# A change to a kernel

A Trainium2 kernel in raw Bass. Each change is traced through the code before it is run; then its result is given, and at the end why.

## The inputs

From the reference program:

~~~python
D_MODEL = 1024
BATCH = 1
SEQ = 256
DEPTH = 1
CHUNK = 64
EPS = 1e-6
GLA_HEADS = 4
GLA_DK = D_MODEL // 2
GLA_DV = D_MODEL
GLA_HK = GLA_DK // GLA_HEADS
GLA_HV = GLA_DV // GLA_HEADS
GLA_GATE_RANK = 16
GLA_GATE_NORMALIZER = 16.0
SSM_EXPAND = 2
SSM_DINNER = SSM_EXPAND * D_MODEL
SSM_HEADDIM = 64
SSM_HEADS = SSM_DINNER // SSM_HEADDIM
SSM_GROUPS = 8
SSM_HPG = SSM_HEADS // SSM_GROUPS
SSM_DSTATE = 128
SSM_CONV = 4
SSM_CONV_DIM = SSM_DINNER + 2 * SSM_GROUPS * SSM_DSTATE
MOE_GROUPS = 4
MOE_EPG = 8
MOE_EXPERTS = MOE_GROUPS * MOE_EPG
MOE_TOPK = 2
MOE_DFF = 256
N_BRANCH = 2
N_MOD = 6
IN_SIZES = (GLA_DK, GLA_DK, GLA_DV, GLA_DV, GLA_GATE_RANK, SSM_DINNER, SSM_CONV_DIM, SSM_HEADS, N_BRANCH * D_MODEL)
D_IN = GLA_DK + GLA_DK + GLA_DV + GLA_DV + GLA_GATE_RANK + SSM_DINNER + SSM_CONV_DIM + SSM_HEADS + N_BRANCH * D_MODEL
kernel_name = 'hybrid_gla_ssd_hmoe_adaln'
~~~

The reference program's inputs, by name, type and shape:

~~~text
x: float32 [1, 256, 1024]
c: float32 [1, 1024]
ada_w: float32 [1, 1024, 6144]
ada_b: float32 [1, 6144]
norm1_g: float32 [1, 1024]
w_in: float32 [1, 1024, 11312]
gla_w_gk2: float32 [1, 16, 512]
gla_b_gk: float32 [1, 512]
gla_norm_g: float32 [1, 256]
conv_w: float32 [1, 4, 4096]
conv_b: float32 [1, 4096]
dt_bias: float32 [1, 32]
a_log: float32 [1, 32]
d_skip: float32 [1, 32]
ssm_norm_g: float32 [1, 2048]
w_oa: float32 [1, 1024, 1024]
w_ob: float32 [1, 2048, 1024]
w_out: float32 [1, 1024, 1024]
norm2_g: float32 [1, 1024]
router_group_w: float32 [1, 1024, 4]
router_group_b: float32 [1, 4]
router_expert_w: float32 [1, 1024, 32]
router_expert_b: float32 [1, 32]
expert_w1: float32 [1, 4, 8, 1024, 256]
expert_w3: float32 [1, 4, 8, 1024, 256]
expert_w2: float32 [1, 4, 8, 256, 1024]
final_norm_g: float32 [1024]
~~~

## The kernel

This version passes the check below. Parts that the changes do not touch are left out, as marked.

~~~python
from contextlib import ExitStack
import concourse.bass as bass
from concourse import mybir
F32, I32 = mybir.dt.float32, mybir.dt.int32
ALU = mybir.AluOpType
ACT = mybir.ActivationFunctionType
AX_X = mybir.AxisListType.X
P = 128
T = 256
TT = T // P
D = 1024
KD = D // P
CH = 64
NC = T // CH
EPS = 1e-6
GH, HK, HV, RANK = 4, 128, 256, 16
SH, SP_, SG, NS = 32, 64, 8, 128
DI = SH * SP_
# ... lines 19 to 25 stand in the diff
               ("dt", SH), ("gate", 2 * D)):
    OFF[_n] = _at
# ... lines 28 to 33 left out
CHUNKS = ([("ada", i) for i in range(4)] + [("xbc", i) for i in range(8)] + [("k", 0), ("q", 0), ("v", 0), ("v", 1)]
# ... lines 35 to 40 left out
MIX = ["cols", "modA"] + [("xT", i) for i in range(4)] + ["small"]
# ... lines 42 to 44 left out
MIX += [("arow", 0, j) for j in range(4)] + [("arow", 1, j) for j in range(4)] + [("cb", 0), ("cb", 1)]
MIX += [("gU", c, hp) for c in range(NC) for hp in range(2)] + [("gO", t, hp) for t in range(TT) for hp in range(2)]
# ... lines 47 to 54 stand in the diff
          router_expert_b, expert_w1, expert_w3, expert_w2, final_norm_g, out):
    with ExitStack() as ctx:
        def sb(name, *dims):
            return ctx.enter_context(nc.sbuf_tensor(name, [P, *dims], F32))
        def sem(name):
            return ctx.enter_context(nc.semaphore(name))
        ring = sb("ring", SLOTS, KD, CW)
        x_sb = sb("x_sb", TT, D)
        hT = sb("hT", KD, T)
        r_k = sb("r_k", 1024)
        r_q = sb("r_q", 1024)
        r_v = sb("r_v", 2048)
# ... lines 67 to 69 left out
        r_bt = sb("r_bt", 2048)
        r_ct = sb("r_ct", 2048)
        r_btm = sb("r_btm", 2048)
        r_lm = sb("r_lm", 4096)
        r_st = sb("r_st", 4096)
        r_pv = sb("r_pv", 3, 512)
        def view(region, pattern, **kw):
            return region[:].rearrange(pattern, **kw)
# ... lines 78 to 88 left out
        xsT = r_lm[:, 2048:4096].rearrange("p (b a t) -> p b a t", b=2, a=4)
# ... lines 90 to 95 stand in the diff
        gsuf_e = r_pv[:, 2, :]
# ... lines 97 to 101 left out
        obT = view(r_lm, "p (m t) -> p m t", m=2 * KD)
# ... lines 103 to 119 stand in the diff
        gk_ls = g_sb[:, 1]
        gk_ls = gk_ls.rearrange("p (t d) -> p t d", t=TT)
# ... lines 122 to 128 stand in the diff
            late[name] = r_btm[:, at:at + size]
            if len(dims) > 1:
                letters = "abc"[:len(dims)]
# ... lines 132 to 145 stand in the diff
        w_down = sb("w_down", 8)
# ... lines 147 to 149 left out
        mod = sb("mod", 48)
        st = sb("st", 16)
        dtb = sb("dtb", 5, TT, SH)
        dt, dA, acum, eacum, dend = (dtb[:, i] for i in range(5))
# ... lines 154 to 168 stand in the diff
        s_dve = sem("s_dve_chain")
        s_act = sem("s_act_chain")
# ... lines 171 to 183 stand in the diff
            return ps[4 + n % 4], 4 + n % 4, n // 4
        def mix_wait(eng, name):
            bank, b, turn = mix(name)
            eng.wait_ge(bank_full[b], turn + 1)
            return bank
        def mix_used(name):
            return bank_free[mix(name)[1]]
        def mix_taken(eng, name):
            _, b, turn = mix(name)
            eng.wait_ge(bank_free[b], turn + 1)
# ... lines 194 to 202 left out
        def unit_taken(eng, name, half):
            _, b, turn = unit(name, half)
            eng.wait_ge(bank_free[b], turn + 1)
        def chunk_used(eng, n):
            kind, i = CHUNKS[n]
            if kind == "ada":
                eng.wait_ge(ada_used, i + 1)
            elif kind == "ob" and i % 2 == 0:
# ... lines 211 to 216 stand in the diff
            return ap.rearrange("p (h q) -> p h q", q=SP_)
# ... lines 218 to 223 stand in the diff
                return w_ob[0, (i % 2) * D:(i % 2 + 1) * D, (i // 2) * CW:(i // 2 + 1) * CW].rearrange(
# ... lines 225 to 228 left out
        def _(sp):
            rowsA = conv_w[0].rearrange("w (t p) -> (w t) p", p=P)
            sp.dma_start(stackA, rowsA).then_inc(s_stack, 16)
            at = 0
# ... lines 233 to 258 left out
            w3v = expert_w3[0].rearrange("g e (k p) f -> (g e) p k f", p=P)
            w2v = expert_w2[0].rearrange("g e (k p) d -> (g e) p k d", p=P)
            for i in range(8):
                mix_taken(sp, ("obT", i))
            def expert(e, u):
                s = (base + u) % SLOTS
                sp.dma_start(ring[:, s, :, 0:FF], w1v[e]).then_inc(slot_full[s], 16)
                sp.dma_start(ring[:, s, :, FF:2 * FF], w3v[e]).then_inc(slot_full[s], 16)
                sp.dma_start(w2_slot[u], w2v[e]).then_inc(w2_full[u], 16)
            for u in range(4):
                chunk_used(sp, base - SLOTS + u)
# ... lines 270 to 278 stand in the diff
            sp.wait_ge(out_done, 16 * TT)
        @block.gpsimd
        def _(pool):
            n = [0]
            def link(ins):
                n[0] += 1
                ins.then_inc(s_pool, 1)
                pool.wait_ge(s_pool, n[0])
            nc.gpsimd.memset(ones[:], 1.0)
# ... lines 288 to 293 stand in the diff
                link(nc.gpsimd.affine_select(out=m, in_=m, compare_op=ALU.is_ge, fill=0.0, base=0,
                                             pattern=[[-CH, 2], [0, w]], channel_multiplier=1))
                link(nc.gpsimd.affine_select(out=m, in_=m, compare_op=ALU.is_ge, fill=0.0, base=CH - 1,
                                             pattern=[[CH, 2], [0, w]], channel_multiplier=-1))
            link(nc.gpsimd.affine_select(out=upto[:], in_=same[:], compare_op=ALU.is_ge, fill=0.0, base=0,
# ... lines 299 to 304 stand in the diff
            pool.wait_ge(eac_done, 1)
# ... lines 306 to 309 left out
            for j in range(4):
# ... lines 311 to 314 left out
                if j >= 2:
                    for t in range(TT):
                        mix_wait(pool, ("diag", j - 2, t))
                    mix_wait(pool, ("U", j - 2, 2))
                src = xs[:, :, j * 512:(j + 1) * 512]
                for t in range(TT):
                    h = slice(8 * j, 8 * j + 8)
                    link(nc.gpsimd.tensor_tensor(heads(xdt[:, b, t]), heads(src[:, t]), over(dt[:, t, h], SP_), ALU.mult))
                    nc.gpsimd.tensor_tensor(heads(xdd[:, b, t]), heads(xdt[:, b, t]), over(dend[:, t, h], SP_),
# ... lines 324 to 331 stand in the diff
            def link(ins):
                n[0] += 1
                ins.then_inc(s_act, 1)
                act.wait_ge(s_act, n[0])
# ... lines 336 to 452 left out
            for i in range(8):
                bank = mix_wait(act, ("obT", i))
# ... lines 455 to 457 left out
                ins.then_inc(mix_used(("obT", i)), 1)
            for t in range(TT):
                unit_taken(act, ("out", 1), t)
            for t in range(TT):
# ... lines 462 to 480 stand in the diff
        @block.vector
        def _(dve):
            n = [0]
            def link(ins):
                n[0] += 1
                ins.then_inc(s_dve, 1)
                dve.wait_ge(s_dve, n[0])
            def rstd(ap, width):
                n_el = ap.free_size()
                m, y, s = (newton[:, i, 0:n_el] for i in range(3))
                if len(ap.shape) == 3:
                    m, y, s = (v.rearrange("p (a b) -> p a b", a=ap.shape[1]) for v in (m, y, s))
                link(nc.vector.tensor_scalar(m, ap, 1.0 / width, EPS, ALU.mult, ALU.add))
                link(nc.vector.tensor_scalar(s.bitcast(I32), m.bitcast(I32), 1, None, ALU.logical_shift_right))
                link(nc.vector.tensor_scalar(y.bitcast(I32), s.bitcast(I32), -1.0, float(0x5F3759DF), ALU.mult, ALU.add))
                for step in range(3):
                    link(nc.vector.tensor_tensor(s, y, y, ALU.mult))
                    link(nc.vector.scalar_tensor_tensor(s, s, -0.5, m, ALU.mult, ALU.mult))
                    link(nc.vector.scalar_tensor_tensor(y if step < 2 else ap, s, 1.5, y, ALU.add, ALU.mult))
# ... lines 500 to 575 left out
            for t in range(TT):
# ... lines 577 to 585 left out
                for j in range(4):
                    bank = mix_wait(dve, ("arow", t, j))
                    ins = nc.vector.tensor_tensor(M[:, t, 8 * j:8 * j + 8], bank[:].rearrange("p (h s) -> p h s", s=CH),
                                                  over(acum[:, t, 8 * j:8 * j + 8], CH), ALU.subtract)
                    ins.then_inc(mix_used(("arow", t, j)), 1)
            for t in range(TT):
                bank = mix_wait(dve, ("cb", t))
                dve.wait_ge(L_done, t + 1)
# ... lines 594 to 599 stand in the diff
                    bank = mix_wait(dve, ("gU", c_, hp))
# ... lines 601 to 655 left out
            dve.wait_ge(y_sq, TT * SG)
            rstd(sss[:, 0], 256)
            for t in range(TT):
# ... lines 659 to 661 left out
                ins.then_inc(ob_done, 1)
            bank = mix_wait(dve, "modB")
            link(nc.vector.tensor_tensor(mod[:, 16:48], bank[:, 0:32], col("ada_b", 16, 32), ALU.add))
# ... lines 665 to 679 stand in the diff
                    unit_taken(dve, ("gate", i), h)
# ... lines 681 to 695 left out
            for i in range(2):
                for t in range(TT):
# ... lines 698 to 702 left out
                    unit_taken(dve, ("out", i), t)
# ... lines 704 to 717 stand in the diff
                                    rb.unsqueeze(1).to_broadcast([P, TT, 36]), ALU.add).then_inc(mix_used("router"), 1)
            mix_taken(dve, "router")
            R = [rt[:, i] for i in range(24)]
            def pick(dst, vals, top, w, tmp):
                link(nc.vector.tensor_tensor(tmp[:, :, 0:w], vals, top.to_broadcast([P, TT, w]), ALU.is_equal))
                link(nc.vector.tensor_tensor(tmp[:, :, 0:w], tmp[:, :, 0:w],
                                             w_down[:, 0:w].unsqueeze(1).to_broadcast([P, TT, w]), ALU.mult))
                link(nc.vector.reduce_max(R[23][:, :, 0:1], tmp[:, :, 0:w], AX_X))
                link(nc.vector.tensor_tensor(dst, tmp[:, :, 0:w], R[23][:, :, 0:1].to_broadcast([P, TT, w]), ALU.is_equal))
# ... lines 727 to 739 left out
            nc.vector.tensor_copy(R[12][:, :, 0:1], R[11][:, :, 0:1]).then_inc(rt_in2, 1)
            pick(R[13], R[10], R[11][:, :, 0:1], EG, R[14])
            dve.wait_ge(rt_e, 1)
            link(nc.vector.reduce_sum(R[15][:, :, 0:1], R[0][:, :, 0:4], AX_X))
            dve.wait_ge(rt_e2, 1)
            link(nc.vector.tensor_scalar(R[16][:, :, 0:1], R[12][:, :, 0:1], 1.0, None, ALU.add))
# ... lines 746 to 784 stand in the diff
        def _(pe):
            def begin(name):
                bank, b, turn = mix(name)
                if turn:
                    pe.wait_ge(bank_free[b], turn)
                return bank
            def full(name):
                return bank_full[mix(name)[1]]
# ... lines 793 to 795 left out
            def mm(o, l, r, start=True, stop=True):
                return nc.tensor.matmul(o, l, r, start=start, stop=stop)
# ... lines 798 to 838 left out
            def transposed(name, pieces, rows=P):
                bank = begin(name)
                at = 0
                for src in pieces:
                    ins = nc.tensor.transpose(bank[:, at:at + P], src, ident[:])
                    at += P
                ins.then_inc(full(name), 1)
# ... lines 846 to 980 left out
            for i in range(4):
# ... lines 982 to 991 left out
                if i == 3:
                    pe.wait_ge(ob_done, TT)
                    for m in range(8):
# ... lines 995 to 1001 stand in the diff
            for i in range(4):
# ... lines 1003 to 1008 left out
            for i in range(2):
                n0, n1 = CHUNK_AT["ob", 2 * i], CHUNK_AT["ob", 2 * i + 1]
                w = [load_wait(n0), load_wait(n1)]
                for half in range(2):
                    bank, b, turn = unit(("ob", i), half)
                    pe.wait_ge(bank_free[b], turn)
                    for a in range(2):
                        m = 2 * half + a
                        for k in range(2 * KD):
                            ins = mm(bank[:, a * T:(a + 1) * T], w[k // KD][:, k % KD, m * P:(m + 1) * P], obT[:, k],
                                     k == 0, k == 2 * KD - 1)
                            if half == 1 and a == 1 and k == KD - 1:
                                ins.then_inc(ob_used, 1)
# ... lines 1022 to 1027 left out
            for i in range(2):
                n = CHUNK_AT["out", i]
# ... lines 1030 to 1036 stand in the diff
            bank = begin("router")
            for t in range(TT):
# ... lines 1039 to 1088 stand in the diff
def kernel(**inputs):
# ... lines 1090 to 1102 left out
~~~

## The check

Each version is built for the chip and then run in the instruction-level simulator with its race detector on. The run must end, and the outputs must be finite and agree with the reference within bounds. A version can fail by a data race, a semaphore race, a deadlock, NaN or inf, wrong values, a read of memory that it has not written, or a refusal by the build. The simulator fills memory that was never written with NaN and refuses most reads of bytes that still belong to an earlier tile.

## Change 1, to the kernel above

~~~diff
--- before.py
+++ after.py
@@ -19,7 +19,8 @@
 CONV_CH, TAPS = DI + 2 * SG * NS, 4
 E, EG, FF = 32, 8, 256
 SLOTS, CW = 4, 512
-W2S = 4
+W = 64
+JOBS = 2 * T // W
 OFF = {}
 _at = 0
 for _n, _w in (("q", 512), ("k", 512), ("v", 1024), ("g", 1024), ("gk", RANK), ("z", DI), ("xbc", CONV_CH),
@@ -47,8 +48,8 @@
 for _j in range(4):
     MIX += [("U", _j, c) for c in range(3)] + [("off", _j, 0), ("off", _j, 1), ("diag", _j, 0), ("diag", _j, 1)]
 MIX += [("oaT", i) for i in range(4)] + [("obT", i) for i in range(8)]
-MIX += ["modB"] + [("gtb", w, h) for w in range(2) for h in range(2)]
-MIX += [("x2T", i) for i in range(4)] + ["router"]
+MIX += ["modB"] + [("gtb", w, h) for w in range(4) for h in range(2)]
+MIX += [("x2T", i) for i in range(4)] + ["router", "pos"]
 MIX_AT = {n: i for i, n in enumerate(MIX)}
 def trunk(nc, x, c, ada_w, ada_b, norm1_g, w_in, gla_w_gk2, gla_b_gk, gla_norm_g, conv_w, conv_b, dt_bias, a_log,
           d_skip, ssm_norm_g, w_oa, w_ob, w_out, norm2_g, router_group_w, router_group_b, router_expert_w,
@@ -90,6 +91,7 @@
         M = view(r_lm, "p (t h s) -> p t h s", t=TT, h=SH)
         rhsL = r_st[:, 0:2048].rearrange("p (h s) -> p h s", h=SH)
         gla_st = view(r_st, "p (c h v) -> p c h v", c=NC, h=GH)
+        zeros = r_st[:, 2048:2048 + D]
         gateT = view(r_st, "p (m t) -> p m t", m=2 * KD)
         gk_abs = r_pv[:, 0, :]
         gk_sp = r_pv[:, 1, :]
@@ -103,17 +105,21 @@
         mT = view(r_bt, "p (m t) -> p m t", m=KD)
         gt1b = view(r_k, "p d -> p d")
         gt2b = view(r_q, "p d -> p d")
+        s2b, sh2b = r_ct[:, 0:D], r_ct[:, D:2 * D]
         diag = r_pv[:, 0:2, :]
         m_tmp = r_pv[:, 2, :]
-        x2n = view(r_v, "p (t d) -> p t d", t=TT)
+        h2 = view(r_v, "p (t d) -> p t d", t=TT)
         w2z = view(r_z, "p (b k d) -> p b k d", b=2, k=2)
         w2x = view(r_xs, "p (b k d) -> p b k d", b=2, k=2)
         w2_slot = [w2z[:, 0], w2z[:, 1], w2x[:, 0], w2x[:, 1]]
-        fng = r_ct[:, 0:1024]
-        hid_s, hid_p, hid_w = r_lm[:, 0:512], r_lm[:, 512:1024], r_lm[:, 1024:1024 + T]
-        moe_dg = r_lm[:, 1536:2048].rearrange("p (b t q) -> p b t q", b=2, t=TT) if False else r_lm[:, 3072:3584].rearrange(
-            "p (b t q) -> p b t q", b=2, t=TT)
-        hid = r_lm[:, 2048:3072].rearrange("p (b f t) -> p b f t", b=2, f=2)
+        fng = r_k[:, 0:D]
+        sq_d = r_bt[:, 0:D]
+        pickS = r_bt[:, D:D + 2 * TT * 2 * W].rearrange("p (b t e r) -> p b t e r", b=2, t=TT, e=2)
+        hsel = r_lm[:, 0:2 * KD * 2 * W].rearrange("p (b k e r) -> p b k e r", b=2, k=KD, e=2)
+        hid_s = r_lm[:, 2048:2048 + 4 * W].rearrange("p (b f) -> p b f", b=2)
+        hid = r_lm[:, 2304:2304 + 4 * W].rearrange("p (b f) -> p b f", b=2)
+        y_row = r_st[0:W, 0:2 * D].rearrange("p (b d) -> p b d", b=2)
+        y_two = view(r_lm, "p (t c d) -> p t c d", t=TT, c=2)
         stackA, stackB = r_z[:, 2048:2176], r_z[:, 2176:2304]
         wsm = r_z[:, 2304:2304 + KD * (RANK + SH)].rearrange("p (k n) -> p k n", k=KD)
         gkT, wgk2 = r_z[0:RANK + 1, 2688:2688 + T], r_z[0:RANK + 1, 2944:2944 + 512]
@@ -122,7 +128,9 @@
         late = {}
         at = 0
         for name, dims in (("wr", (KD, 36)), ("rb", (36,)), ("lg", (TT, 36)), ("rt", (24, TT, 8)), ("rt4", (TT, 4, EG)),
-                           ("comb", (TT, E))):
+                           ("mask", (TT, E)), ("rank1", (TT, E)), ("ohG", (2 * TT, E)), ("ohx", (2 * TT, E)),
+                           ("cnt", (4, E)), ("jv", (6, JOBS)), ("jp", (TT, JOBS)),
+                           ("ix", (8, 2 * TT)), ("ints", (16,))):
             size = 1
             for d in dims:
                 size *= d
@@ -132,14 +140,20 @@
                 late[name] = late[name].rearrange("p (" + " ".join(letters) + ") -> p " + " ".join(letters),
                                                   **dict(zip(letters, dims)))
             at += size
-        wr, rb, lg, rt, rt4, comb = (late[k] for k in ("wr", "rb", "lg", "rt", "rt4", "comb"))
+        wr, rb, lg, rt, rt4, mask, rank1, ohG, ohx, cnt, jv, jp, ix = (late[k] for k in (
+            "wr", "rb", "lg", "rt", "rt4", "mask", "rank1", "ohG", "ohx", "cnt", "jv", "jp", "ix"))
+        jt = hT[:].rearrange("p k t -> p (k t)")[:, 0:3 * JOBS * E].rearrange("p (a b) -> p a b", b=E)
+        jobs_i = late["ints"][:, 0:JOBS + 1].bitcast(I32)
+        rows_i = late["ints"][:, 12:16].bitcast(I32)
         sq = sb("sq", 256)
         newton = sb("newton", 3, 16)
-        sq_d = r_ct[:, 1024:2048]
         ident = sb("ident", P)
         same = sb("same", P)
         upto = sb("upto", P)
         after = sb("after", P)
+        earlier = sb("earlier", P)
+        count = sb("count", W + 1)
+        count0, count1 = count[:, 0:W], count[:, 1:W + 1]
         upto1 = sb("upto1", CH)
         inch = sb("inch", 2, P)
         ones = sb("ones", P)
@@ -154,15 +168,21 @@
         dt_abs = sb("dt_abs", TT, SH)
         cdec = sb("cdec", NC, SH)
         gdec = sb("gdec", GH, NC)
-        gss = sb("gss", 2, TT, GH)
-        sss = sb("sss", 2, TT, SG)
+        gss = sb("gss", 1, TT, GH)
+        sss = sb("sss", 1, TT, SG)
         ps = [ctx.enter_context(nc.psum_tensor(f"ps{i}", [P, 512], F32)) for i in range(8)]
         slot_full = [sem(f"slot_full{i}") for i in range(SLOTS)]
-        slot_free = [sem(f"slot_free{i}") for i in range(SLOTS)]
         bank_full = [sem(f"bank_full{i}") for i in range(8)]
         bank_free = [sem(f"bank_free{i}") for i in range(8)]
-        w2_full = [sem(f"w2_full{i}") for i in range(W2S)]
-        w2_free = [sem(f"w2_free{i}") for i in range(W2S)]
+        w2_full, up_full, silu_up, hid_ok, down_full, y_lo, y_hi, y_stored = (
+            [sem(f"{n}{i}") for i in range(4)] for n in ("w2_full", "up_full", "silu_up", "hid_ok", "down_full", "y_lo",
+                                                         "y_hi", "y_stored"))
+        pick_ok, sel_full, sel_taken = ([sem(f"{n}{i}") for i in range(2)] for n in ("pick_ok", "sel_full", "sel_taken"))
+        (jobs_ok, x_free, x_loaded, x_pick, x_sel, x_taken, x_up, x_silu, x_hid, x_down, x_lo, x_hi, x_stored, moe_done,
+         rows_ok, y_sum, rows_zeroed) = (sem(n) for n in (
+            "jobs_ok x_free x_loaded x_pick x_sel x_taken x_up x_silu x_hid x_down x_lo x_hi x_stored moe_done "
+            "rows_ok y_sum rows_zeroed").split())
+        y_two_ok = [sem(f"y_two_ok{t}") for t in range(TT)]
         s_stack, s_x, s_small, s_rows, s_wr, s_fng = (sem(n) for n in ("s_stack", "s_x", "s_small", "s_rows", "s_wr", "s_fng"))
         s_const = sem("s_const")
         s_pool = sem("s_pool_chain")
@@ -171,13 +191,13 @@
         (x_sq, xn_done, cols_done, cact_done, hT_done, sm_done, a_exp, dt_sp, dA_done, ones_done, conv_step,
          conv_done, silu_done, gk_in, gk_l, gk_done, gsuf_done, kdec_done, gdec_done, ac_done, eac_done,
          rhs_done, seg_unused, L_done, M_done, gO_sq, oa_done, xdt_done, xdd_done, skip_done, y_done, y_sq,
-         ob_done, mod_done, diag_done, x2_done, x2_sq, x2n_done, rt_in, rt_e, rt_in2, rt_e2, comb_done,
-         combT_done, hs_done, hp_done, hw_done, dg_done, hid_done, y_moe, x3_sq, fin_done, out_done, ada_used, moe_h, ob_used,
+         ob_done, mod_done, diag_done, x2_done, x2_sq, x2n_done, rt_in, rt_e, rt_in2, rt_e2, mask_ok,
+         hs_done, hp_done, hw_done, dg_done, hid_done, y_moe, x3_sq, fin_done, out_done, ada_used, moe_h, ob_used,
          y_evac,) = (sem(n) for n in (
             "x_sq xn_done cols_done cact_done hT_done sm_done a_exp dt_sp dA_done ones_done conv_step "
             "conv_done silu_done gk_in gk_l gk_done gsuf_done kdec_done gdec_done ac_done eac_done rhs_done "
             "seg_unused L_done M_done gO_sq oa_done xdt_done xdd_done skip_done y_done y_sq ob_done mod_done "
-            "diag_done x2_done x2_sq x2n_done rt_in rt_e rt_in2 rt_e2 comb_done combT_done hs_done hp_done hw_done dg_done "
+            "diag_done x2_done x2_sq x2n_done rt_in rt_e rt_in2 rt_e2 mask_ok hs_done hp_done hw_done dg_done "
             "hid_done y_moe x3_sq fin_done out_done ada_used moe_h ob_used y_evac ").split())
         def mix(name):
             n = MIX_AT[name]
@@ -211,6 +231,10 @@
                 eng.wait_ge(ob_used, i // 2 + 1)
             else:
                 unit_wait(eng, (kind, i // 2 if kind == "ob" else i), 1)
+        def wait_turn(eng, sems, i, c, per=1):
+            v = (i + (c // len(sems) + 1)) * per
+            if not isinstance(v, int) or v > 0:
+                eng.wait_ge(sems[c % len(sems)], v)
         def col(name, i=0, n=1):
             return cols[:, COL[name] + i:COL[name] + i + n]
         def heads(ap):
@@ -218,6 +242,7 @@
         def over(ap, n):
             return ap.unsqueeze(len(ap.shape)).to_broadcast([*ap.shape, n])
         w_in2, ada2 = w_in[0], ada_w[0]
+        y_rows = nc.dram_tensor("y_rows", [(E + JOBS) * W, D], F32, kind="Internal").ap()
         def chunk_src(kind, i):
             w, at = {"ada": (ada2, 0), "oa": (w_oa[0], 0), "out": (w_out[0], 0)}.get(kind, (w_in2, OFF.get(kind, 0)))
             if kind == "ob":
@@ -270,9 +295,28 @@
                 expert(u, u)
             with sp.Fori(1, E // 4) as i:
                 for u in range(4):
-                    sp.wait_ge(slot_free[(base + u) % SLOTS], i)
-                    sp.wait_ge(w2_free[u], i)
+                    wait_turn(sp, up_full, i, u - 4)
+                    wait_turn(sp, down_full, i, u - 4)
                     expert(i * 4 + u, u)
+            for k in range(4):
+                sp.wait_ge(y_stored[k], 16 * (E // 4))
+            sp.wait_ge(jobs_ok, 1)
+            sp.wait_ge(rows_zeroed, 16 * (JOBS * W // P))
+            sp.sem_inc(x_free, 1)
+            extra = sp.value_load(jobs_i[0:1, JOBS:JOBS + 1], min_val=0, max_val=JOBS)
+            with sp.If(extra > 0):
+                with sp.Fori(1, extra + 1) as j:
+                    sp.wait_ge(x_free, j)
+                    e = sp.value_load(jobs_i[0:1, bass.ds(j - 1, 1)], min_val=0, max_val=E - 1)
+                    sp.dma_start(ring[:, 0, :, 0:FF], w1v[e]).then_inc(x_loaded, 16)
+                    sp.dma_start(ring[:, 0, :, FF:2 * FF], w3v[e]).then_inc(x_loaded, 16)
+                    sp.dma_start(w2_slot[0], w2v[e]).then_inc(x_loaded, 16)
+                    sp.wait_ge(x_lo, j)
+                    sp.wait_ge(x_hi, j)
+                    sp.dma_start(y_rows[bass.ds(j * W + (E - 1) * W, W), :], y_row[:, 0]).then_inc(x_stored, 16)
+                    sp.wait_ge(x_stored, j * 16)
+                    sp.sem_inc(x_free, 1)
+            sp.sem_inc(moe_done, 1)
             for t in range(TT):
                 sp.wait_ge(fin_done, t + 1)
                 sp.dma_start(out[0, t * P:(t + 1) * P, :], x_sb[:, t]).then_inc(out_done, 16)
@@ -288,6 +332,9 @@
             nc.gpsimd.memset(ident[:], 0.0)
             nc.gpsimd.memset(inch[:], 1.0)
             link(nc.gpsimd.memset(same[:], 1.0))
+            link(nc.gpsimd.memset(zeros, 0.0))
+            for i in range(JOBS * W // P):
+                pool.dma_start(y_rows[E * W + i * P:E * W + (i + 1) * P, :], zeros).then_inc(rows_zeroed, 16)
             link(nc.gpsimd.affine_select(out=ident[:], in_=ident[:], compare_op=ALU.not_equal, fill=1.0, base=0,
                                          pattern=[[-1, P]], channel_multiplier=1))
             for m, w in ((same[:].rearrange("p (j t) -> p j t", j=2), CH), (inch[:], P)):
@@ -299,6 +346,11 @@
                                          pattern=[[1, P]], channel_multiplier=-1))
             link(nc.gpsimd.affine_select(out=after[:], in_=same[:], compare_op=ALU.is_ge, fill=0.0, base=-1,
                                          pattern=[[-1, P]], channel_multiplier=1))
+            link(nc.gpsimd.memset(earlier[:], 1.0))
+            link(nc.gpsimd.affine_select(out=earlier[:], in_=earlier[:], compare_op=ALU.is_ge, fill=0.0, base=-1,
+                                         pattern=[[1, P]], channel_multiplier=-1))
+            link(nc.gpsimd.iota(count[:], pattern=[[1, W + 1]], base=0, channel_multiplier=0,
+                                allow_small_or_imprecise_dtypes=True))
             link(nc.gpsimd.iota(w_down[:], pattern=[[-1, 8]], base=8, channel_multiplier=0,
                                 allow_small_or_imprecise_dtypes=True))
             nc.gpsimd.tensor_tensor(upto1[:], upto[:, 0:CH], upto[:, CH:P], ALU.add).then_inc(s_const, 1)
@@ -324,8 +376,17 @@
                                             ALU.mult).then_inc(xdd_done, 1)
                     nc.gpsimd.tensor_tensor(heads(src[:, t]), heads(src[:, t]), over(rows[:, 2, h], SP_),
                                             ALU.mult).then_inc(skip_done, 1)
-            mix_wait(pool, ("off", 3, 1))
+            for t in range(TT):
+                unit_taken(pool, ("out", 1), t)
             pool.dma_start(fng, final_norm_g.partition_broadcast(P)).then_inc(s_fng, 16)
+            pool.wait_ge(rows_ok, 1)
+            pool.wait_ge(moe_done, 1)
+            for t in range(TT):
+                for c_ in range(2):
+                    pool.indirect_dma_start(
+                        out=y_two[:, t, c_], out_offset=None, in_=y_rows[:, :],
+                        in_offset=bass.IndirectOffsetOnAxis(ap=rows_i[:, 2 * t + c_:2 * t + c_ + 1], axis=0)
+                    ).then_inc(y_two_ok[t], 16)
         @block.scalar
         def _(act):
             n = [0]
@@ -462,19 +523,61 @@
                 if t:
                     act.wait_ge(x2_sq, t)
                 nc.scalar.activation(sq_d, x_sb[:, t], ACT.Square, accum_out=st[:, 2 + t:3 + t]).then_inc(x2_sq, 1)
+            for i in range(4):
+                bank = mix_wait(act, ("x2T", i))
+                nc.scalar.copy(hT[:, 2 * i:2 * i + 2].rearrange("p k t -> p (k t)"), bank[:]).then_inc(
+                    mix_used(("x2T", i)), 1)
             act.wait_ge(rt_in, 1)
             nc.scalar.activation(rt[:, 0, :, 0:4], rt[:, 0, :, 0:4], ACT.Exp).then_inc(rt_e, 1)
             act.wait_ge(rt_in2, 1)
             nc.scalar.activation(rt[:, 12, :, 0:1], rt[:, 12, :, 0:1], ACT.Exp).then_inc(rt_e2, 1)
-            with act.Fori(0, E // 4) as i:
-                for u in range(4):
-                    e = i * 4 + u
-                    act.wait_ge(moe_h, e + 1)
-                    act.wait_ge(hid_done, e + 1)
-                    nc.scalar.activation(hid_s, ps[4][:], ACT.Silu).then_inc(hs_done, 1)
-            act.wait_ge(y_moe, 1)
-            for t in range(TT):
-                act.wait_ge(y_evac, t + 1)
+            def take_selected(i, d):
+                wait_turn(act, sel_full, i, d)
+                for k in range(2):
+                    ins = nc.scalar.copy(hsel[:, d % 2, 4 * k:4 * k + 4].rearrange("p k e r -> p (k e r)"), ps[6 + k][:])
+                ins.then_inc(sel_taken[d % 2], 1)
+            def silu_of(i, c_):
+                wait_turn(act, up_full, i, c_)
+                wait_turn(act, hid_ok, i, c_ - 2)
+                nc.scalar.activation(hid_s[:, c_ % 2], ps[c_ % 2][:, 0:2 * W], ACT.Silu).then_inc(silu_up[c_ % 4], 1)
+            def output_low(i, c_, e):
+                wait_turn(act, down_full, i, c_)
+                wait_turn(act, y_stored, i, c_ - 2, 16)
+                nc.scalar.copy(y_row[:, c_ % 2, 0:512], ps[2 + 2 * (c_ % 2)][0:W, :]).then_inc(y_lo[c_ % 4], 1)
+                wait_turn(act, y_lo, i, c_)
+                wait_turn(act, y_hi, i, c_)
+                act.dma_start(y_rows[bass.ds(e * W, W), :], y_row[:, c_ % 2]).then_inc(y_stored[c_ % 4], 16)
+            def four_experts(i, last=False):
+                for q in range(2):
+                    c_ = 2 * q
+                    if not (last and q == 1):
+                        take_selected(i, q + 1)
+                    silu_of(i, c_ + 1)
+                    output_low(i, c_, i * 4 + c_)
+                    if not (last and q == 1):
+                        silu_of(i, c_ + 2)
+                    output_low(i, c_ + 1, i * 4 + (c_ + 1))
+            take_selected(0, 0)
+            silu_of(0, 0)
+            four_experts(0)
+            with act.Fori(1, E // 4 - 1) as i:
+                four_experts(i)
+            four_experts(E // 4 - 1, last=True)
+            act.wait_ge(jobs_ok, 1)
+            extra = act.value_load(jobs_i[0:1, JOBS:JOBS + 1], min_val=0, max_val=JOBS)
+            with act.If(extra > 0):
+                with act.Fori(1, extra + 1) as j:
+                    act.wait_ge(x_sel, j)
+                    for k in range(2):
+                        ins = nc.scalar.copy(hsel[:, 0, 4 * k:4 * k + 4, 0, :], ps[6 + k][:, 0:4 * W].rearrange(
+                            "p (k r) -> p k r", k=4))
+                    ins.then_inc(x_taken, 1)
+                    act.wait_ge(x_up, j)
+                    nc.scalar.activation(hid_s[:, 0], ps[0][:, 0:2 * W], ACT.Silu).then_inc(x_silu, 1)
+                    act.wait_ge(x_down, j)
+                    nc.scalar.copy(y_row[:, 0, 0:512], ps[2][0:W, :]).then_inc(x_lo, 1)
+            for t in range(TT):
+                act.wait_ge(y_sum, t + 1)
                 if t:
                     act.wait_ge(x3_sq, t)
                 nc.scalar.activation(sq_d, x_sb[:, t], ACT.Square, accum_out=st[:, 4 + t:5 + t]).then_inc(x3_sq, 1)
@@ -594,6 +697,7 @@
                 Mt = M[:, t].rearrange("p (g r) s -> p g r s", g=SG)
                 cb = bank[:].rearrange("p (g s) -> p g s", g=SG).unsqueeze(2).to_broadcast([P, SG, 4, CH])
                 nc.vector.tensor_tensor(Mt, Mt, cb, ALU.mult).then_inc(mix_used(("cb", t)), 1)
+            dve.wait_ge(rows_zeroed, 16 * (JOBS * W // P))
             mix_taken(dve, "gdec")
             for c_ in range(NC):
                 for hp in range(2):
@@ -665,15 +769,15 @@
             nc.vector.scalar_tensor_tensor(mod[:, 32:40], mod[:, 32:40], 1.0, col("norm2", 0, 8), ALU.add,
                                            ALU.mult).then_inc(mix_used("modB"), 1)
             mix_taken(dve, "modB")
-            for w in range(2):
+            for w in range(4):
                 for h in range(2):
-                    at = (16, 40)[w] + 4 * h
+                    at = (16, 24, 32, 40)[w] + 4 * h
                     nc.vector.tensor_tensor(diag[:, h].rearrange("p (k q) -> p k q", k=4),
                                             ident[:].unsqueeze(1).to_broadcast([P, 4, P]), over(mod[:, at:at + 4], P),
                                             ALU.mult).then_inc(diag_done, 1)
                 for h in range(2):
                     bank = mix_wait(dve, ("gtb", w, h))
-                    nc.vector.tensor_copy((gt1b, gt2b)[w][:, h * 512:(h + 1) * 512], bank[:]).then_inc(
+                    nc.vector.tensor_copy((gt1b, sh2b, s2b, gt2b)[w][:, h * 512:(h + 1) * 512], bank[:]).then_inc(
                         mix_used(("gtb", w, h)), 1)
             for i in range(4):
                 for h in range(2):
@@ -704,14 +808,8 @@
             dve.wait_ge(x2_sq, TT)
             rstd(st[:, 2:4], D)
             for t in range(TT):
-                nc.vector.tensor_scalar(x2n[:, t], x_sb[:, t], st[:, 2 + t:3 + t], None, ALU.mult).then_inc(x2n_done, 1)
-            for i in range(4):
-                bank = mix_wait(dve, ("x2T", i))
-                for a in range(2):
-                    k = 2 * i + a
-                    ins = nc.vector.tensor_scalar(hT[:, k], bank[:, a * T:(a + 1) * T], mod[:, 32 + k:33 + k],
-                                                  mod[:, 24 + k:25 + k], ALU.mult, ALU.add)
-                ins.then_inc(mix_used(("x2T", i)), 1)
+                link(nc.vector.scalar_tensor_tensor(h2[:, t], x_sb[:, t], st[:, 2 + t:3 + t], s2b, ALU.mult, ALU.mult))
+                nc.vector.tensor_tensor(h2[:, t], h2[:, t], sh2b, ALU.add).then_inc(x2n_done, 1)
             bank = mix_wait(dve, "router")
             dve.wait_ge(s_wr, 64)
             nc.vector.tensor_tensor(lg, bank[:, 0:TT * 36].rearrange("p (t n) -> p t n", t=TT),
@@ -746,39 +844,110 @@
             link(nc.vector.tensor_tensor(R[16][:, :, 0:1], R[16][:, :, 0:1], R[15][:, :, 0:1], ALU.mult))
             link(nc.vector.reciprocal(R[17][:, :, 0:1], R[16][:, :, 0:1]))
             link(nc.vector.tensor_tensor(R[18][:, :, 0:1], R[17][:, :, 0:1], R[12][:, :, 0:1], ALU.mult))
-            link(nc.vector.tensor_tensor(R[8], R[8], R[17][:, :, 0:1].to_broadcast([P, TT, EG]), ALU.mult))
-            link(nc.vector.tensor_tensor(R[13], R[13], R[18][:, :, 0:1].to_broadcast([P, TT, EG]), ALU.mult))
             link(nc.vector.tensor_tensor(R[19], R[8], R[13], ALU.add))
-            nc.vector.tensor_tensor(comb.rearrange("p t (g e) -> p t g e", g=4), over(R[2][:, :, 0:4], EG),
-                                    R[19].unsqueeze(2).to_broadcast([P, TT, 4, EG]), ALU.mult).then_inc(comb_done, 1)
-            dve.wait_ge(comb_done, 1)
-            with dve.Fori(0, E // 4) as i:
-                for u in range(4):
-                    e = i * 4 + u
-                    for t in range(TT):
-                        ins = nc.vector.tensor_scalar(moe_dg[:, u % 2, t], ident[:], comb[:, t, bass.ds(e, 1)], None, ALU.mult)
-                    ins.then_inc(dg_done, 1)
-                    dve.wait_ge(moe_h, e + 1)
-                    nc.vector.tensor_copy(hid_w, ps[6][:, 0:T]).then_inc(hw_done, 1)
-                    dve.wait_ge(hw_done, e + 1)
-                    nc.vector.tensor_tensor(hid_p.rearrange("p (f t) -> p f t", f=2), ps[5][:].rearrange(
-                        "p (f t) -> p f t", f=2), hid_w.unsqueeze(1).to_broadcast([P, 2, T]), ALU.mult).then_inc(hp_done, 1)
-                    dve.wait_ge(hp_done, e + 1)
-                    dve.wait_ge(hs_done, e + 1)
-                    nc.vector.tensor_tensor(hid[:, u % 2].rearrange("p f t -> p (f t)"), hid_p, hid_s, ALU.mult
-                                            ).then_inc(hid_done, 1)
-            dve.wait_ge(y_moe, 1)
-            for t in range(TT):
-                if t:
-                    dve.wait_ge(y_evac, t)
-                link(nc.vector.tensor_tensor(m_tmp, ps[2 * t][:], gt2b[:, 0:512], ALU.mult))
-                link(nc.vector.tensor_tensor(x_sb[:, t, 0:512], x_sb[:, t, 0:512], m_tmp, ALU.add))
-                link(nc.vector.tensor_tensor(m_tmp, ps[2 * t + 1][:], gt2b[:, 512:], ALU.mult))
-                nc.vector.tensor_tensor(x_sb[:, t, 512:], x_sb[:, t, 512:], m_tmp, ALU.add).then_inc(y_evac, 1)
-            dve.wait_ge(x3_sq, TT)
-            rstd(st[:, 4:6], D)
+            nc.vector.tensor_tensor(mask.rearrange("p t (g e) -> p t g e", g=4), over(R[2][:, :, 0:4], EG),
+                                    R[19].unsqueeze(2).to_broadcast([P, TT, 4, EG]), ALU.mult).then_inc(mask_ok, 1)
+            bank = mix_wait(dve, "pos")
+            dve.wait_ge(mask_ok, 1)
+            nc.vector.scalar_tensor_tensor(rank1, bank[:, 0:TT * E].rearrange("p (t e) -> p t e", t=TT), 1.0, mask,
+                                           ALU.add, ALU.mult)
+            link(nc.vector.tensor_copy(cnt[:, 0], bank[:, TT * E:(TT + 1) * E]))
+            def pick(i, d, pair):
+                wait_turn(dve, sel_full, i, d - 2)
+                nc.vector.tensor_tensor(pickS[:, d % 2], over(rank1[:, :, bass.ds(pair * 2, 2)], W),
+                                        count1.unsqueeze(1).unsqueeze(1).to_broadcast([P, TT, 2, W]),
+                                        ALU.is_equal).then_inc(pick_ok[d % 2], 1)
+            pick(0, 0, 0)
+            pick(0, 1, 1)
+            need, upto_e, before_e = cnt[:, 1], cnt[:, 2], cnt[:, 3]
+            link(nc.vector.tensor_scalar(need, cnt[:, 0], W + 0.5, None, ALU.is_ge))
+            for n_w in range(2, T // W):
+                link(nc.vector.scalar_tensor_tensor(need, cnt[:, 0], n_w * W + 0.5, need, ALU.is_ge, ALU.add))
+            link(nc.vector.tensor_tensor_scan(upto_e, need, need, 0.0, ALU.add, ALU.bypass))
+            link(nc.vector.tensor_tensor(before_e, upto_e, need, ALU.subtract))
+            wide = lambda ap: ap.unsqueeze(1).to_broadcast([P, JOBS, E])
+            nth = over(count0[:, 0:JOBS], E)
+            of_job, tmp_j, tmp_k = (jt[:, i * JOBS:(i + 1) * JOBS] for i in range(3))
+            link(nc.vector.tensor_tensor(of_job, wide(before_e), nth, ALU.is_le))
+            link(nc.vector.tensor_tensor(tmp_j, wide(upto_e), nth, ALU.is_gt))
+            link(nc.vector.tensor_tensor(of_job, of_job, tmp_j, ALU.mult))
+            link(nc.vector.tensor_tensor(tmp_j, of_job, wide(count0[:, 0:E]), ALU.mult))
+            link(nc.vector.reduce_sum(jv[:, 0], tmp_j, AX_X))
+            link(nc.vector.tensor_tensor(tmp_k, of_job, wide(before_e), ALU.mult))
+            link(nc.vector.reduce_sum(jv[:, 1], tmp_k, AX_X))
+            link(nc.vector.tensor_tensor(jv[:, 2], count1[:, 0:JOBS], jv[:, 1], ALU.subtract))
+            for t in range(TT):
+                link(nc.vector.tensor_tensor(tmp_j, of_job, wide(rank1[:, t]), ALU.mult))
+                link(nc.vector.reduce_sum(jv[:, 3], tmp_j, AX_X))
+                link(nc.vector.scalar_tensor_tensor(jp[:, t], jv[:, 2], -float(W), jv[:, 3], ALU.mult, ALU.add))
+            nc.vector.tensor_copy(jobs_i[:, 0:JOBS], jv[:, 0])
+            nc.vector.tensor_copy(jobs_i[:, JOBS:JOBS + 1], upto_e[:, E - 1:E]).then_inc(jobs_ok, 1)
+            for c_, hot in enumerate((R[8], R[13])):
+                for t in range(TT):
+                    link(nc.vector.tensor_tensor(ohG[:, 2 * t + c_].rearrange("p (g e) -> p g e", g=4),
+                                                 over(R[2][:, t, 0:4], EG),
+                                                 hot[:, t].unsqueeze(1).to_broadcast([P, 4, EG]), ALU.mult))
+            by_tok = lambda ap: ap.unsqueeze(1).to_broadcast([P, 2 * TT, E])
+            ohx4 = ohx.rearrange("p (t c) e -> p t c e", t=TT)
+            ohG4 = ohG.rearrange("p (t c) e -> p t c e", t=TT)
+            link(nc.vector.tensor_tensor(ohx4, ohG4, rank1.unsqueeze(2).to_broadcast([P, TT, 2, E]), ALU.mult))
+            link(nc.vector.reduce_sum(ix[:, 0], ohx, AX_X))
+            link(nc.vector.tensor_tensor(ohx, ohG, by_tok(count0[:, 0:E]), ALU.mult))
+            link(nc.vector.reduce_sum(ix[:, 1], ohx, AX_X))
+            link(nc.vector.tensor_tensor(ohx, ohG, by_tok(before_e), ALU.mult))
+            link(nc.vector.reduce_sum(ix[:, 2], ohx, AX_X))
+            link(nc.vector.tensor_scalar(ix[:, 3], ix[:, 0], W + 0.5, None, ALU.is_ge))
+            link(nc.vector.scalar_tensor_tensor(ix[:, 4], ix[:, 2], float(E - 1), ix[:, 1], ALU.add, ALU.subtract))
+            link(nc.vector.tensor_tensor(ix[:, 4], ix[:, 4], ix[:, 3], ALU.mult))
+            link(nc.vector.tensor_tensor(ix[:, 4], ix[:, 4], ix[:, 1], ALU.add))
+            link(nc.vector.scalar_tensor_tensor(ix[:, 4], ix[:, 4], float(W), ix[:, 0], ALU.mult, ALU.add))
+            link(nc.vector.tensor_scalar(ix[:, 4], ix[:, 4], -1.0, None, ALU.add))
+            nc.vector.tensor_copy(rows_i, ix[:, 4]).then_inc(rows_ok, 1)
+            def hidden(i, c_):
+                wait_turn(dve, silu_up, i, c_)
+                nc.vector.tensor_tensor(hid[:, c_ % 2], ps[c_ % 2][:, 2 * W:4 * W], hid_s[:, c_ % 2], ALU.mult).then_inc(
+                    hid_ok[c_ % 4], 1)
+            def output_high(i, c_):
+                wait_turn(dve, down_full, i, c_)
+                wait_turn(dve, y_stored, i, c_ - 2, 16)
+                nc.vector.tensor_copy(y_row[:, c_ % 2, 512:], ps[3 + 2 * (c_ % 2)][0:W, :]).then_inc(y_hi[c_ % 4], 1)
+            def four_experts(i, last=False):
+                for q in range(2):
+                    c_ = 2 * q
+                    if not last:
+                        pick(i, q + 2, i * 2 + (q + 2))
+                    hidden(i, c_ + 1)
+                    output_high(i, c_)
+                    if not (last and q == 1):
+                        hidden(i, c_ + 2)
+                    output_high(i, c_ + 1)
+            hidden(0, 0)
+            four_experts(0)
+            with dve.Fori(1, E // 4 - 1) as i:
+                four_experts(i)
+            four_experts(E // 4 - 1, last=True)
+            dve.wait_ge(jobs_ok, 1)
+            extra = dve.value_load(jobs_i[0:1, JOBS:JOBS + 1], min_val=0, max_val=JOBS)
+            with dve.If(extra > 0):
+                with dve.Fori(1, extra + 1) as j:
+                    dve.wait_ge(x_free, j)
+                    nc.vector.tensor_tensor(pickS[:, 0, :, 0, :], jp[:, :, bass.ds(j - 1, 1)].to_broadcast([P, TT, W]), count1.unsqueeze(1).to_broadcast([P, TT, W]), ALU.is_equal
+                        ).then_inc(x_pick, 1)
+                    dve.wait_ge(x_silu, j)
+                    nc.vector.tensor_tensor(hid[:, 0], ps[0][:, 2 * W:4 * W], hid_s[:, 0], ALU.mult).then_inc(x_hid, 1)
+                    dve.wait_ge(x_down, j)
+                    nc.vector.tensor_copy(y_row[:, 0, 512:], ps[3][0:W, :]).then_inc(x_hi, 1)
+            for t in range(TT):
+                dve.wait_ge(y_two_ok[t], 32)
+                link(nc.vector.tensor_scalar(y_two[:, t, 0], y_two[:, t, 0], R[17][:, t, 0:1], None, ALU.mult))
+                link(nc.vector.scalar_tensor_tensor(y_two[:, t, 0], y_two[:, t, 1], R[18][:, t, 0:1], y_two[:, t, 0],
+                                                    ALU.mult, ALU.add))
+                link(nc.vector.tensor_tensor(y_two[:, t, 0], y_two[:, t, 0], gt2b, ALU.mult))
+                nc.vector.tensor_tensor(x_sb[:, t], x_sb[:, t], y_two[:, t, 0], ALU.add).then_inc(y_sum, 1)
             dve.wait_ge(s_fng, 16)
             for t in range(TT):
+                dve.wait_ge(x3_sq, t + 1)
+                rstd(st[:, 4 + t:5 + t], D)
                 nc.vector.scalar_tensor_tensor(x_sb[:, t], x_sb[:, t], st[:, 4 + t:5 + t], fng, ALU.mult,
                                                ALU.mult).then_inc(fin_done, 1)
         @block.tensor
@@ -995,7 +1164,7 @@
                         transposed(("obT", m), [z_tm[:, t, (2 * m + a) * P:(2 * m + a + 1) * P] for a in range(2)
                                                 for t in range(TT)])
             modulation(4, 12, "modB")
-            for w in range(2):
+            for w in range(4):
                 for h in range(2):
                     pe.wait_ge(diag_done, 2 * w + h + 1)
                     mm(begin(("gtb", w, h))[:], ones[:], diag[:, h]).then_inc(full(("gtb", w, h)), 1)
@@ -1030,7 +1199,7 @@
                 close(("out", i), n, token_major(("out", i), n, mT))
             pe.wait_ge(x2n_done, TT)
             for i in range(4):
-                transposed(("x2T", i), [x2n[:, t, (2 * i + a) * P:(2 * i + a + 1) * P] for a in range(2) for t in range(TT)])
+                transposed(("x2T", i), [h2[:, t, (2 * i + a) * P:(2 * i + a + 1) * P] for a in range(2) for t in range(TT)])
             for i in range(4):
                 mix_taken(pe, ("x2T", i))
             pe.wait_ge(s_wr, 64)
@@ -1039,50 +1208,80 @@
                 for k in range(KD):
                     ins = mm(bank[:, t * 36:(t + 1) * 36], hT[:, k, t * P:(t + 1) * P], wr[:, k], k == 0, k == KD - 1)
             ins.then_inc(full("router"), 1)
-            mix_taken(pe, "router")
+            pe.wait_ge(mask_ok, 1)
+            bank = begin("pos")
+            mm(bank[:, 0:E], earlier[:], mask[:, 0])
+            mm(bank[:, E:2 * E], earlier[:], mask[:, 1], True, False)
+            mm(bank[:, E:2 * E], ones[:], mask[:, 0], False, True)
+            mm(bank[:, 2 * E:3 * E], ones[:], mask[:, 0], True, False)
+            mm(bank[:, 2 * E:3 * E], ones[:], mask[:, 1], False, True).then_inc(full("pos"), 1)
+            mix_taken(pe, ("x2T", 3))
+            for i in range(2):
+                for t in range(TT):
+                    unit_taken(pe, ("out", i), t)
             base = len(CHUNKS)
-            def up(e, s, k, given, par):
-                pe.wait_ge(slot_full[s], k)
-                pe.wait_ge(hid_done, given)
+            def gather(onehots, w, sel):
+                for k in range(KD):
+                    for t in range(TT):
+                        ins = mm(ps[6 + k // 4][:, (k % 4) * w:(k % 4 + 1) * w], h2[:, t, k * P:(k + 1) * P],
+                                 onehots[:, t], t == 0, t == TT - 1)
+                ins.then_inc(sel, 1)
+            def up(s, bank, rows_, done):
                 for m in range(4):
-                    bank = ps[4 + m // 2]
-                    for kk in range(KD):
-                        ins = mm(bank[:, (m % 2) * T:(m % 2 + 1) * T], ring[:, s, kk, m * P:(m + 1) * P], hT[:, kk],
-                                 kk == 0, kk == KD - 1)
-                ins.then_inc(slot_free[s], 1)
-                pe.wait_ge(dg_done, e)
-                mm(ps[6][:, 0:T], ones[:], moe_dg[:, par].rearrange("p t q -> p (t q)")).then_inc(moe_h, 1)
-            def before(s):
-                return 16 * len([i for i in range(base) if i % SLOTS == s])
-            def down(w2, full_at, hid_at, par, first=False, last=False):
-                pe.wait_ge(w2_full[w2], full_at)
-                pe.wait_ge(hid_done, hid_at)
-                for t in range(TT):
-                    for n in range(2):
-                        for f in range(2):
-                            ins = mm(ps[2 * t + n][:], hid[:, par, f, t * P:(t + 1) * P],
-                                     w2_slot[w2][:, f, n * 512:(n + 1) * 512], first and f == 0, last and f == 1)
-                ins.then_inc(w2_free[w2], 1)
-            for i in range(2):
-                for t in range(TT):
-                    unit_taken(pe, ("out", i), t)
-            def up_static(e):
-                s = (base + e) % SLOTS
-                up(e + 1, s, before(s) + 32 * (e // 4 + 1), e + 1, e % 2)
-            up_static(0)
-            up_static(1)
-            down(0, 16, 2, 0, first=True)
-            with pe.Fori(0, 7) as i:
-                for u in range(4):
-                    e1 = 2 + u
-                    s = (base + e1) % SLOTS
-                    up(i * 4 + (e1 + 1), s, i * 32 + (before(s) + 32 * (e1 // 4 + 1)), i * 4 + (e1 + 1), e1 % 2)
-                    down((e1 - 1) % 4, i * 16 + 16 * ((e1 - 1) // 4 + 1), i * 4 + (e1 + 1), (e1 - 1) % 2)
-            for e in (30, 31):
-                up_static(e)
-                down((e - 1) % 4, 16 * ((e - 1) // 4 + 1), e + 1, (e - 1) % 2)
-            down(3, 16 * 8, E + 1, 1, last=True)
-            mm(ps[7][:, 0:1], ident[:], ones[:, 0:1]).then_inc(y_moe, 1)
+                    for k in range(KD):
+                        ins = mm(bank[:, m * W:(m + 1) * W], ring[:, s, k, m * P:(m + 1) * P], rows_[:, k], k == 0,
+                                 k == KD - 1)
+                ins.then_inc(done, 1)
+            def down(w2, hidden_, banks, done):
+                for n in range(2):
+                    for f in range(2):
+                        ins = mm(banks[n][0:W, :], hidden_[:, f * W:(f + 1) * W], w2[:, f, n * 512:(n + 1) * 512], f == 0,
+                                 f == 1)
+                ins.then_inc(done, 1)
+            def select(i, d):
+                wait_turn(pe, pick_ok, i, d)
+                wait_turn(pe, sel_taken, i, d - 1)
+                gather(pickS[:, d % 2], 2 * W, sel_full[d % 2])
+            def up_of(i, c_):
+                s = (base + c_) % SLOTS
+                before = 16 * len([n for n in range(base) if n % SLOTS == s])
+                pe.wait_ge(slot_full[s], i * 32 + (before + 32 * (c_ // 4 + 1)))
+                wait_turn(pe, sel_taken, i, c_ // 2)
+                wait_turn(pe, hid_ok, i, c_ - 2)
+                up(s, ps[c_ % 2], hsel[:, (c_ // 2) % 2, :, c_ % 2], up_full[c_ % 4])
+            def down_of(i, c_):
+                wait_turn(pe, w2_full, i, c_, 16)
+                wait_turn(pe, hid_ok, i, c_)
+                wait_turn(pe, y_lo, i, c_ - 2)
+                wait_turn(pe, y_hi, i, c_ - 2)
+                down(w2_slot[c_ % 4], hid[:, c_ % 2], ps[2 + 2 * (c_ % 2):4 + 2 * (c_ % 2)], down_full[c_ % 4])
+            def four_experts(i, last=False):
+                for q in range(2):
+                    c_ = 2 * q
+                    if not (last and q == 1):
+                        select(i, q + 1)
+                    up_of(i, c_ + 1)
+                    down_of(i, c_)
+                    if not (last and q == 1):
+                        up_of(i, c_ + 2)
+                    down_of(i, c_ + 1)
+            select(0, 0)
+            up_of(0, 0)
+            four_experts(0)
+            with pe.Fori(1, E // 4 - 1) as i:
+                four_experts(i)
+            four_experts(E // 4 - 1, last=True)
+            pe.wait_ge(jobs_ok, 1)
+            extra = pe.value_load(jobs_i[0:1, JOBS:JOBS + 1], min_val=0, max_val=JOBS)
+            with pe.If(extra > 0):
+                with pe.Fori(1, extra + 1) as j:
+                    pe.wait_ge(x_pick, j)
+                    gather(pickS[:, 0, :, 0], W, x_sel)
+                    pe.wait_ge(x_taken, j)
+                    pe.wait_ge(x_loaded, j * 48)
+                    up(0, ps[0], hsel[:, 0, :, 0], x_up)
+                    pe.wait_ge(x_hid, j)
+                    down(w2_slot[0], hid[:, 0], ps[2:4], x_down)
 _INS = ["x", "c", "ada_w", "ada_b", "norm1_g", "w_in", "gla_w_gk2", "gla_b_gk", "gla_norm_g", "conv_w", "conv_b",
         "dt_bias", "a_log", "d_skip", "ssm_norm_g", "w_oa", "w_ob", "w_out", "norm2_g", "router_group_w",
         "router_group_b", "router_expert_w", "router_expert_b", "expert_w1", "expert_w3", "expert_w2", "final_norm_g"]
~~~

### Trace

1. Hunks in order.
 - Constants: `W = 64`, `JOBS = 8`. MIX: `gtb` grows to 8 entries, `pos` is added.
 - Views: `zeros` in r_st; `s2b/sh2b` in r_ct; `h2` in r_v; `fng` in r_k; `sq_d`, `pickS` in r_bt; `hsel`, `hid_s`, `hid`, `y_two` in r_lm; `y_row` in r_st; late tables in r_btm; `jt` over hT; new `earlier`, `count`.
 - Semaphores: rings of four and two, the `x_*` set; `gss`, `sss` are halved. Helper `wait_turn`; DRAM `y_rows`.
 - SP: new turn waits, overflow loop. Pool: zero stores, `earlier`, `count`, indirect gathers.
 - ACT: x2T evacuation, expert pipeline, overflow. DVE: `h2`, ranks, job tables, pipeline, final sum.
 - PE: `pos`, gather, up, down, overflow.

2. Sizes. The late tables sum to 288+36+72+384+64+64+64+128+128+128+48+16+32+16 = 1468 of 2048. `pickS` takes 512 after 1024 of r_bt. `hsel` ends at 2048, `hid_s` at 2304, `hid` at 2560. `y_two` is 4096. `jt` is 768 of 2048. `y_rows` has 40*64 = 2560 rows, and the four zero stores cover 2048 to 2559. All fit. SBUF growth is under 1 KiB.

3. Does zeroing collide in r_st? `link(memset(zeros))` precedes the stores, and `rhsL` stops at 2048. `gla_st` is filled from gU after `dve.wait_ge(rows_zeroed, 64)`, the full count of four DMAs. Some r_st users may lie in left-out lines; the printed ones are ordered.

4. Are the reused regions dead?
 - `fng` overwrites `gt1b` after both halves of ("out",1) are taken.
 - ACT writes `sq_d` over mT after the same waits.
 - `s2b/sh2b` replace r_ct after modB, which PE issues behind the SSM matmuls; the Trainium skill's TensorE page says matmuls complete in program order.
 - `diag` is rewritten for w+1 only after `mix_wait` on both banks of w. PE waits `2*w+h+1`, so for w=3 it waits 7 and 8, matching eight increments. Offsets 16, 24, 32, 40 are gate, shift, scale, gate.

5. Is the router input right? `h2 = x*rstd*s2b + sh2b`, with a link between. The transposed bank holds k then token, and ACT copies it in that order to two k of hT. PE takes all four x2T before the router.

6. `pos`: `earlier` keeps column m minus p minus 1 at least 0, so p<m. Tile 1 adds all of tile 0; the counts add both. Each start is followed at once by its own accumulation, so clearing the bank's bits harms no open group. The removed `mix_taken(pe, "router")` is covered by `mask_ok`, since the router bank is read well before mask. `rank1` is 1-based and 0 where unrouted.
 The two `pick` functions share a name; do the router calls get the wrong one? They execute before the second def, so they get the old one.

7. Job tables. `need` counts thresholds 64.5, 128.5, 192.5. Total assignments are 512 and an expert has at most 256, so two full experts give 6 extra jobs, below 8. `upto_e` is the running sum and `before_e` is exclusive. For job j, `jp = rank - 64*(j+1-before)`, in 1..64 for its own window. Example: rank 65, before 0, j 0 gives 1. The row is `(31+before)*64 + rank - 1` = 2048, and SP's first store goes to `1*64+31*64` = 2048. They agree. With rank 10 and expert 5 the row is 329, in the main block.

8. Turn arithmetic on the first trip. `select(0,0)`: pick_ok[0]>=1; sel_taken at d=-1 gives 0 and is skipped. ps6 and ps7 are free, as x2T is taken. `up_of(0,0)` needs sel_taken[0]>=1. PE runs sel1, up1, down0, up2, down1, sel2, up3, down2, up4, down3. ACT runs take0, silu0, take1, silu1, low0, silu2, low1, take2, silu3. DVE runs hidden0, pick2, hidden1, high0, hidden2, high1, pick3. Each wait points to work issued earlier elsewhere, so no cycle appears.

9. Middle trip, i=3. `select(3,1)` is pair 7 on index 1, needing pick_ok[1]>=4 and sel_taken[0]>=4. `pick(3,2)` waits sel_full[0]>=4, pair 6, before overwriting buffer 0 with pair 8. ACT's take of pair 7 overwrites pair 5 after silu of expert 11 has waited for that up. `output_low(3,0)` waits y_stored[2]>=48, expert 10, which shares y_row 0. SP at i=3 waits up_full[u]>=3 and down_full[u]>=3.
 `up_of(3,4)` waits for 96+before+64, expert 16's two loads. These match.

10. Last trip, i=7. Pair 15 is the last select, and `last` drops pair 16 on PE and ACT. DVE's last picks came at i=6, pairs 14 and 15. Expert 31 ends with down, low, high. y_stored[k] reaches 128, as SP expects.

11. Buffer hazards. Does `hidden` overwrite `hid` before PE reads it? hidden2 follows high0, which waits down_full[0]. ps0/ps1: PE waits hid_ok of c-2, and hidden itself waits silu, so ACT and DVE do not read one bank together. ps2 to ps5: PE waits y_lo and y_hi of c-2. The store waits both halves. Where two copies share one increment, the second carries it; ACT and DVE are strict FIFO by the Trainium skill.

12. Overflow loop. SP raises x_free to 1 after all main stores and the zero rows landed. DVE waits it before pickS and PE waits x_pick, so main buffers are drained. In trip j x_loaded reaches 48j in full; x_stored is waited at 16j before x_free rises. If extra is 0, all four engines skip together.

13. Gather. Pool waits rows_ok and moe_done; the latter follows every main and overflow store, whose reads cover hid and hsel use, so writing `y_two` over r_lm is ordered. Each t has its own semaphore, waited at the full 32. Unused rows are never addressed.

14. Final norm: per t, x3_sq>=t+1, then rstd on one column and fng after s_fng. The ACT squares wait y_sum.

15. Operand legality. GpSimd touches no PSUM; DVE inputs have at most one PSUM tensor. `onehots[:, t]` is a [P,2,64] moving operand against a flat 128-column output: element counts agree, though the builder's shape test is not visible. `gss` index 1 could occur in left-out lines; `rstd(sss[:, 0], 256)` uses only index 0.

16. Weighing: nothing certain is found. The riskiest new access is the indirect read into `y_two`, closed by `pool.wait_ge(moe_done, 1)` behind the y_stored and x_stored waits. The residual doubt is the builder's view of the new shapes and the unseen early users of r_st. The forecast is a pass.

Verdict before the run: it passes the check (chance of passing: 73 in 100).

### Result

The version passed the check.

## Why change 1 passed

A near version failed with a semaphore race:

~~~text
SemaphoreRace: DVE (I-2031) waits for semaphore $173 y_two_ok >= 32, which can be met by Pool (I-399) (incremented it to 16), Pool (I-402) (incremented it to 32) and also by Pool (I-405) (incremented it to 48), Pool (I-408) (incremented it to 64): on hardware the wait may pass after either.
~~~

From that version to this one:

~~~diff
--- before.py
+++ after.py
@@ -180,7 +180,8 @@
         pick_ok, sel_full, sel_taken = ([sem(f"{n}{i}") for i in range(2)] for n in ("pick_ok", "sel_full", "sel_taken"))
         (jobs_ok, x_free, x_loaded, x_pick, x_sel, x_taken, x_up, x_silu, x_hid, x_down, x_lo, x_hi, x_stored, moe_done,
-         rows_ok, y_two_ok, y_sum, rows_zeroed) = (sem(n) for n in (
+         rows_ok, y_sum, rows_zeroed) = (sem(n) for n in (
             "jobs_ok x_free x_loaded x_pick x_sel x_taken x_up x_silu x_hid x_down x_lo x_hi x_stored moe_done "
-            "rows_ok y_two_ok y_sum rows_zeroed").split())
+            "rows_ok y_sum rows_zeroed").split())
+        y_two_ok = [sem(f"y_two_ok{t}") for t in range(TT)]
         s_stack, s_x, s_small, s_rows, s_wr, s_fng = (sem(n) for n in ("s_stack", "s_x", "s_small", "s_rows", "s_wr", "s_fng"))
         s_const = sem("s_const")
@@ -386,5 +387,5 @@
                         out=y_two[:, t, c_], out_offset=None, in_=y_rows[:, :],
                         in_offset=bass.IndirectOffsetOnAxis(ap=rows_i[:, 2 * t + c_:2 * t + c_ + 1], axis=0)
-                    ).then_inc(y_two_ok, 16)
+                    ).then_inc(y_two_ok[t], 16)
         @block.scalar
         def _(act):
@@ -938,5 +939,5 @@
                     nc.vector.tensor_copy(y_row[:, 0, 512:], ps[3][0:W, :]).then_inc(x_hi, 1)
             for t in range(TT):
-                dve.wait_ge(y_two_ok, 32 * (t + 1))
+                dve.wait_ge(y_two_ok[t], 32)
                 link(nc.vector.tensor_scalar(y_two[:, t, 0], y_two[:, t, 0], R[17][:, t, 0:1], None, ALU.mult))
                 link(nc.vector.scalar_tensor_tensor(y_two[:, t, 0], y_two[:, t, 1], R[18][:, t, 0:1], y_two[:, t, 0],
~~~

The tightest place is the return of the expert rows. Pool issues four indirect DMAs into `y_two`, two per token tile, without waiting between them, while DVE waits for both of tile t before its first read. The line that keeps this right is `).then_inc(y_two_ok[t], 16)` with `dve.wait_ge(y_two_ok[t], 32)`: each semaphore can only ever reach 32, so 32 means both gathers of that tile have landed.

In the near version all four incremented one `y_two_ok`, and tile 0 waited for 32. The message says that Pool (I-399) and (I-402) can meet that wait, and also (I-405) and (I-408), which the program order counts to 48 and 64. These are likely the gathers of tile 0 and tile 1.

The deciding rule is on the Trainium skill's DMA page and agrees with the message: the engines of a DMA finish independently, so increments of a later DMA in flight can fill an earlier DMA's count. DVE could then have scaled rows of tile 0 not yet landed; that outcome on the chip is not run. The other end is held by `pool.wait_ge(moe_done, 1)`, which comes after every printed wait for `y_stored` and `x_stored`.

The trace in hindsight. The forecast was right. Step 13 decided it: "Each t has its own semaphore, waited at the full 32", though it did not spell out that later gathers could fill a shared count.

Step 7's "two full experts give 6 extra jobs" is true but not the worst case: seven experts with 65 tokens use 455 of 512 assignments and need 7 jobs, still below 8.

Step 3 rested partly on left-out users of `r_st`, step 4 on left-out lines around the reused regions. Step 15 left the builder's shape test for `onehots[:, t]` open; the pass settles that test, and the checker's view of the region reuse.

To carry over. When several DMAs in flight share a completion semaphore, check that each wait counts every increment that is ordered neither after the wait nor after the increments it counts; where a wait leaves such an increment out, count it too, order it so, or give each group its own semaphore.
